# A change to a kernel

A Trainium2 kernel in raw Bass. Each change is traced through the code before it is run; then its result is given, and at the end why.

## The inputs

From the reference program:

~~~python
D_MODEL = 1024
BATCH = 1
SEQ = 256
DEPTH = 2
N_META = 16
N_EVEN = (DEPTH + 1) // 2
N_ODD = DEPTH // 2
EPS = 1e-6
CONV_CH = D_MODEL // 2
CONV_WIDTH = 31
SB_HEADS = 8
SB_HEAD_DIM = 64
SB_WIDTH = SB_HEADS * SB_HEAD_DIM
Q_BLOCK = 128
EVEN_IN = 2 * CONV_CH + 3 * SB_WIDTH
EVEN_MIX = CONV_CH + SB_WIDTH
LRU_WIDTH = 1408
LRU_BLOCKS = 16
LRU_BLOCK_DIM = LRU_WIDTH // LRU_BLOCKS
LRU_CONV_WIDTH = 4
LRU_C = 8.0
D_FF = 2688
N_EXPERTS = 8
TOP_K = 2
D_FF_EXPERT = 3584
kernel_name = 'hybrid_conv_stickbreak_rglru_moe'
_drawn_inputs = setup_inputs
def setup_inputs(seed: int = 0) -> dict:
    key = jax.random.key(seed)
    ks = list(jax.random.split(key, 40))
    D = D_MODEL
    PE, PO = N_EVEN, N_ODD
    def nrm(k, shape, scale):
        return scale * jax.random.normal(k, shape, jnp.float32)
    def gain(k, shape):
        return 1.0 + 0.05 * jax.random.normal(k, shape, jnp.float32)
    u = jax.random.uniform(ks[26], (PO, LRU_WIDTH), jnp.float32, 0.9, 0.999)
    p = u ** (1.0 / LRU_C)
    lru_lambda = jnp.log(p) - jnp.log1p(-p)
    return {
        'x': nrm(ks[0], (BATCH, SEQ, D), 1.0),
        'meta_tokens': nrm(ks[1], (N_META, D), 1.0),
        'mix_norm_even': gain(ks[2], (PE, D)),
        'w_in_even': nrm(ks[3], (PE, D, EVEN_IN), D ** -0.5),
        'conv_w': nrm(ks[4], (PE, CONV_WIDTH, CONV_CH), CONV_WIDTH ** -0.5),
        'conv_b': nrm(ks[5], (PE, CONV_CH), 0.01),
        'conv_ln_g': gain(ks[6], (PE, CONV_CH)),
        'conv_ln_b': nrm(ks[7], (PE, CONV_CH), 0.01),
        'q_norm_g': gain(ks[8], (PE, SB_HEAD_DIM)),
        'k_norm_g': gain(ks[9], (PE, SB_HEAD_DIM)),
        'w_out_even': nrm(ks[10], (PE, EVEN_MIX, D), EVEN_MIX ** -0.5),
        'ffn_norm_even': gain(ks[11], (PE, D)),
        'ffn_w_gate': nrm(ks[12], (PE, D, D_FF), D ** -0.5),
        'ffn_w_up': nrm(ks[13], (PE, D, D_FF), D ** -0.5),
        'ffn_w_down': nrm(ks[14], (PE, D_FF, D), D_FF ** -0.5),
        'mix_norm_odd': gain(ks[15], (PO, D)),
        'w_in_odd': nrm(ks[16], (PO, D, 2 * LRU_WIDTH), D ** -0.5),
        'lru_conv_w': nrm(ks[17], (PO, LRU_CONV_WIDTH, LRU_WIDTH), LRU_CONV_WIDTH ** -0.5),
        'lru_conv_b': nrm(ks[18], (PO, LRU_WIDTH), 0.01),
        'gate_r_w': nrm(ks[19], (PO, LRU_BLOCKS, LRU_BLOCK_DIM, LRU_BLOCK_DIM), LRU_BLOCK_DIM ** -0.5),
        'gate_r_b': nrm(ks[20], (PO, LRU_WIDTH), 0.01),
        'gate_i_w': nrm(ks[21], (PO, LRU_BLOCKS, LRU_BLOCK_DIM, LRU_BLOCK_DIM), LRU_BLOCK_DIM ** -0.5),
        'gate_i_b': nrm(ks[22], (PO, LRU_WIDTH), 0.01),
        'lru_lambda': lru_lambda,
        'w_out_odd': nrm(ks[23], (PO, LRU_WIDTH, D), LRU_WIDTH ** -0.5),
        'ffn_norm_odd': gain(ks[24], (PO, D)),
        'router_w': nrm(ks[25], (PO, D, N_EXPERTS), D ** -0.5),
        'moe_w_gate': nrm(ks[27], (PO, N_EXPERTS, D, D_FF_EXPERT), D ** -0.5),
        'moe_w_up': nrm(ks[28], (PO, N_EXPERTS, D, D_FF_EXPERT), D ** -0.5),
        'moe_w_down': nrm(ks[29], (PO, N_EXPERTS, D_FF_EXPERT, D), D_FF_EXPERT ** -0.5),
    }
def setup_inputs(seed=0):
    import zlib
    import numpy as np
    out = dict(_drawn_inputs(seed))
    spreads = {}
    factors = {'conv_ln_b': 3.759, 'q_norm_g': 2.806, 'gate_r_b': 31.391, 'gate_i_b': 8.0}
    for name, (base, spread) in spreads.items():
        noise = np.random.default_rng([zlib.crc32(name.encode()), seed]).standard_normal(out[name].shape)
        drawn = base * np.exp(spread * noise) if base else spread * noise
        out[name] = __import__('jax').numpy.asarray(drawn.astype(out[name].dtype))
    for name, factor in factors.items():
        out[name] = (out[name] * factor).astype(out[name].dtype)
    return out
~~~

## The kernel

This version passes the check below. Parts that the changes do not touch are left out, as marked.

~~~python
import numpy as np
import concourse.bass as bass
from concourse import mybir
from contextlib import ExitStack
F32 = mybir.dt.float32
F32R = mybir.dt.float32r
I32 = mybir.dt.int32
ALU = mybir.AluOpType
ACT = mybir.ActivationFunctionType
AX = mybir.AxisListType
D = 1024
SEQ = 256
META = 16
T = SEQ + META
KD = D // 128
# ... lines 16 to 24 left out
LRU = 1408
KL = LRU // 128
LRU_BLOCK = 88
LRU_CONV = 4
# ... lines 29 to 32 left out
assert sum(WIDTHS) == FE
# ... lines 34 to 37 left out
for _name, _n in (("mix_norm_even", KD), ("ffn_norm_even", KD), ("mix_norm_odd", KD), ("conv_w", CONV_W * CT),
                  ("conv_b", CT), ("ln_g", CT), ("ln_b", CT), ("q_g", 1), ("k_g", 1), ("lru_conv_w", LRU_CONV * KL),
                  ("lru_conv_b", KL), ("r_b", KL), ("i_b", KL), ("lam", KL), ("router", KD * NE)):
# ... lines 41 to 82 left out
def band_inputs(m):
    return [i for i in (m - 1, m, m + 1) if 0 <= i < KL]
BAND_UNITS = [[m for m in (2 * j, 2 * j + 1) if m < KL] for j in range((KL + 1) // 2)]
BAND_TILES = [(m, g, i) for ms in BAND_UNITS for m in ms for g in range(2) for i in band_inputs(m)]
def unit_table():
    units = []
    for c in range(2):
        units.append(("w_in_even", 256 * c, KD, 256))
        units.append(("w_in_even", CONV_CH + 256 * c, KD, 256))
    for c in range(4):
        units.append(("w_in_even", 2 * CONV_CH + 256 * c, KD, 256))
    units.append(("w_v", 0, KD // 2, 512))
    units.append(("w_v", KD // 2, KD // 2, 512))
    for c in range(4):
        units.append(("w_out_even", 256 * c, KD, 256))
    for c in range((KF + 1) // 2):
        w = min(256, D_FF - 256 * c)
        units.append(("ffn_w_gate", 256 * c, KD, w))
        units.append(("ffn_w_up", 256 * c, KD, w))
    for c in range(4):
# ... lines 103 to 115 stand in the diff
UNITS = unit_table()
U_CONV, U_Q, U_K, U_V, U_OUT_E = 0, 4, 6, 8, 10
# ... lines 118 to 125 stand in the diff
PRODUCTS_PER_PAIR, CONV_PER_PAIR = 12, 8
PROD = 4
RAW = 7
MOE_RAW = 14
HI = 6
WIDTH = 2048
PER_ITEM = 3 * sum(WIDTHS) * D // (128 * WIDTH)
assert PER_ITEM % MOE_RAW == 0 and PER_ITEM % HI == 0
MAX_EXTRA = 4
ITEMS = NE + MAX_EXTRA + 1
# ... lines 136 to 143 stand in the diff
    return sum(2 * n_units(x) for x in range(s)) + sum(n_units(x) for x in range(s - 1))
def u_unit(s):
    return g_unit(s) + n_units(s)
def d_unit(s):
# ... lines 148 to 154 left out
def trunk_kernel(nc, a, out):
    base = [(nc.sbuf_base + 63) // 64 * 64]
    ctx = ExitStack()
    def sb(name, shape, dt=F32):
        n = 4
        for s in shape[1:]:
            n *= s
        t = nc.alloc_sbuf_tensor_at(name, shape, dt, offset=base[0])
        base[0] += (n + 31) // 32 * 32
        return t
    with ctx:
        raw = [sb(f"raw{i}", [128, WIDTH]) for i in range(RAW)]
        base[0] -= RAW * 4 * WIDTH
# ... lines 168 to 173 left out
        top = base[0]
        h = sb("h", [128, KD, T])
        hn_top = base[0]
        hn_hi = sb("hn_hi", [128, KD, T], F32R)
        hn_lo = sb("hn_lo", [128, KD, T], F32R)
        scr = sb("scr", [128, KD, T])
        rs = sb("rs", [128, 2, T])
        phase = base[0]
        mix_hi = sb("mix_hi", [128, KD, T], F32R)
        mix_lo = sb("mix_lo", [128, KD, T], F32R)
# ... lines 184 to 194 left out
        e_end = base[0]
        base[0] = phase
# ... lines 197 to 200 left out
        f_end = base[0]
        base[0] = phase
        xb_hi = sb("xb_hi", [128, KL, T], F32R)
        xb_lo = sb("xb_lo", [128, KL, T], F32R)
        over_xb = base[0]
        gg = sb("gg", [128, KL, SEQ])
        rg = sb("rg", [128, KL, T])
        ig = sb("ig", [128, KL, T])
        xbf = sb("xbf", [128, 2, T])
# ... lines 210 to 219 stand in the diff
        acc = sb("acc", [128, 2, D])
        sel_m = sb("sel_m", [128, 2, CHUNK])
        sel_t = sb("sel_t", [128, 2 * CHUNK])
        cmpa = sb("cmpa", [128, 2 * NE, NE])
        cmpb = sb("cmpb", [128, 2 * NE, NE])
        assert base[0] <= tt_end
        base[0] = tt_end
        gain = sb("gain", [128, D])
        assert base[0] <= hn_top + 2 * 4 * KD * T
        xs = sb("xs", [128, 2, D])
        xe_hi = sb("xe_hi", [128, KD, CHUNK], F32R)
        xe_lo = sb("xe_lo", [128, KD, CHUNK], F32R)
        turn_top = base[0]
        ht_hi = sb("ht_hi", [128, 1024], F32R)
        ht_lo = sb("ht_lo", [128, 1024], F32R)
        base[0] -= 4 * 1024
        s_t = sb("s_t", [128, 8 * SMALL])
        h_t_f = sb("h_t_f", [128, 8 * SMALL])
        row_top = base[0]
# ... lines 239 to 257 left out
        m_end = base[0]
        base[0] = turn_top
        xnt = sb("xnt", [128, KD, SEQ])
        assert base[0] <= row_top
        base[0] = row_top
        sq = sb("sq", [128, D])
        base[0] = top
        silu = sb("silu", [128, 1024])
        hb = sb("hb", [128, 1024])
        assert base[0] <= hn_top
        base[0] = nc.sbuf_usable_end // 32 * 32 - 7 * 4 * WIDTH
        assert m_end <= base[0] and over_xb <= base[0] + 4 * WIDTH, (m_end, over_xb, base[0])
        over_xb_raw = sb("over_xb_raw", [128, WIDTH])
        over_gates_raw = [sb(f"over_gates_raw{i}", [128, WIDTH]) for i in range(6)]
        base[0] -= 7 * 4 * WIDTH
# ... lines 273 to 276 left out
        assert max(e_end, f_end, o_end) <= nc.sbuf_usable_end, (top, e_end, f_end, o_end, m_end)
        P = ctx.enter_context(nc.psum_tensor("P", [128, 8, 512], F32))
# ... lines 279 to 284 left out
        def sem(name):
            return ctx.enter_context(nc.semaphore(name))
# ... lines 287 to 293 left out
        turned_h, h_tok_ready = sem("turned_h"), sem("h_tok_ready")
        hi_ready = sem("hi_ready")
        lo_ready = sem("lo_ready")
        unit_used = sem("unit_used")
# ... lines 298 to 318 left out
        ffn_silu, ffn_h, ffn_hi, ffn_lo, added_f = (sem(n) for n in ("ffn_silu", "ffn_h", "ffn_hi", "ffn_lo", "added_f"))
        xb_ready, xb_hi_ready, xb_lo_ready, gelu_ready, gates_ready = (
            sem(n) for n in ("xb_ready", "xb_hi_ready", "xb_lo_ready", "gelu_ready", "gates_ready"))
# ... lines 322 to 328 stand in the diff
            sem(n) for n in ("xt_done", "xt_copied", "logits_done", "lmax_ready", "lexp_ready", "chosen_ready",
                             "slots_done", "items_ready", "head_ready"))
        sel_ready, gathered, xe_hi_ready, xe_ready = (sem(n) for n in ("sel_ready", "gathered", "xe_hi_ready", "xe_ready"))
# ... lines 332 to 339 left out
        view = {"w_in_even": km(a["w_in_even"][0]), "w_v": km(a["w_in_even"][0])[:, :, 2 * CONV_CH + 1024:EVEN_IN],
                "w_out_even": km(a["w_out_even"][0]), "ffn_w_gate": km(a["ffn_w_gate"][0]),
                "ffn_w_up": km(a["ffn_w_up"][0]), "ffn_w_down": km(a["ffn_w_down"][0]),
                "w_in_odd": km(a["w_in_odd"][0]), "w_out_odd": km(a["w_out_odd"][0])}
# ... lines 344 to 353 left out
            return UNITS[u][2] * UNITS[u][3]
        def pair(u):
            return 2 * (u % 3)
# ... lines 357 to 363 stand in the diff
            return moe_raw_lo[k % MOE_RAW][:, :]
        def by_partition(t, n):
            return t[:, 0:128 * n].rearrange("t (j p) -> t p j", p=128)
# ... lines 367 to 378 left out
        def _(sp):
            h_t = a["h_t"].rearrange("p (k t) -> p k t", k=KD)
            for c in range(2):
                sp.dma_start(h[:, 4 * c:4 * c + 4], h_t[:, 4 * c:4 * c + 4]).then_inc(h_in[c], 16)
            sp.dma_start(vec[:, :], a["vec"]).then_inc(params_in, 16)
            for u in range(U_MOE):
                if u == 2:
                    sp.dma_start(con[:, :], a["con"]).then_inc(con_in, 16)
                if u >= RAW:
                    sp.wait_ge(unit_used, u - RAW + 1)
# ... lines 389 to 395 stand in the diff
            w_down = [a["moe_w_down"][0][:, sum(WIDTHS[0:s]):sum(WIDTHS[0:s + 1]), :]
                      .rearrange("e (p j) m -> e p j m", p=128) for s in range(STEPS)]
# ... lines 398 to 404 stand in the diff
                        sp.wait_ge(unit_used, U_MOE)
                    else:
                        sp.wait_ge(unit_used, nth(i, PER_ITEM, U_MOE + k - MOE_RAW + 1))
                    sp.dma_start(moe_raw[k % MOE_RAW][:, :].rearrange("p (k m) -> p k m", k=kk), src)\
                        .then_inc(moe_full[k % MOE_RAW], 16)
                for s in range(STEPS + 1):
                    if s < STEPS:
                        f = slice(sum(WIDTHS[0:s]), sum(WIDTHS[0:s + 1]))
# ... lines 413 to 420 left out
            def expert_of(n):
                return sp.value_load(head_i[0:1, bass.ds(n, 1)], min_val=0, max_val=NE - 1)
            load_expert(0, 0, first=True)
            sp.wait_ge(head_ready, 1)
            with sp.Fori(0, (NE - 2) // 2) as p:
# ... lines 426 to 428 left out
            sp.wait_ge(head_ready, 2)
            extra = sp.value_load(head_i[0:1, 0:1], min_val=0, max_val=MAX_EXTRA)
            with sp.If(extra > 0):
                with sp.Fori(0, extra) as j:
                    load_expert(j + NE, expert_of(j + NE))
            sp.wait_ge(acc_added, 4 * extra + 4 * NE)
            sp.dma_start(out[0].rearrange("(c p) d -> p c d", p=128), acc[:, :, :]).then_inc(stored, 16)
            sp.wait_ge(stored, 16)
        @block.gpsimd
        def _(pool):
# ... lines 439 to 441 left out
            def sums(x0, x1):
                for x in range(x0, x1):
# ... lines 444 to 447 left out
                    pool.tensor_tensor(cacc[:, c, n:T], cacc[:, c, n:T], prod[:, x % PROD, 0:T - n], ALU.add)\
# ... lines 449 to 451 left out
            assert made[-2] == made[-1]
# ... lines 453 to 457 left out
            for j, ms in enumerate(BAND_UNITS):
                m0, n = ms[0], len(ms)
                pool.wait_ge(xb_lo_ready, len(BAND_UNITS))
                if j >= 1:
                    pool.wait_ge(xi_ready, j)
                pool.tensor_tensor(xbf[:, 0:n], xb_hi[:, m0:m0 + n].bitcast(F32), xb_lo[:, m0:m0 + n].bitcast(F32),
                                   ALU.add).then_inc(xi_sum, 1)
                pool.wait_ge(xi_sum, j + 1)
                pool.wait_ge(gates_ready, j + 1)
                pool.tensor_tensor(ig[:, m0:m0 + n], ig[:, m0:m0 + n], xbf[:, 0:n], ALU.mult).then_inc(xi_ready, 1)
        @block.scalar
        def _(act):
            steps = [0]
            def step(ins):
                steps[0] += 1
                ins.then_inc(act_step, 1)
                act.wait_ge(act_step, steps[0])
            def split_hi(u):
                act.wait_ge(raw_full[u % RAW], 16 * (u // RAW + 1))
                if u >= HI:
                    act.wait_ge(unit_used, u - HI + 1)
                w = unit_width(u)
                act.activation(whi[u % HI][:, 0:w], raw[u % RAW][:, 0:w], ACT.Copy).then_inc(hi_ready, 1)
# ... lines 481 to 487 left out
            def norm_high(n):
                act.wait_ge(ss_ready, n + 1)
                inverse_root(rs[:, 0], P[:, 7, 0:T], D, root_ready)
                for c in range(4):
                    act.wait_ge(nf_ready, KD * n + 2 * c + 2)
                    act.activation(hn_hi[:, 2 * c:2 * c + 2], scr[:, 2 * c:2 * c + 2], ACT.Copy).then_inc(nhi_ready, 1)
            products_at = [0]
            def products(n):
                for x in range(products_at[0], min(products_at[0] + n, 2 * CONV_W)):
# ... lines 497 to 501 left out
                    else:
                        if x - 2 >= PROD:
                            act.wait_ge(pool_conv, x - 2 - PROD + 1)
                        act.activation(prod[:, (x - 2) % PROD, 0:T - s], uin[:, c, 0:T - s], ACT.Copy, scale=w)\
                            .then_inc(prod_ready, 1)
                products_at[0] = min(products_at[0] + n, 2 * CONV_W)
            def after(u):
                if u in (1, 3):
                    act.wait_ge(unit_used, u + 1)
                    if u == 3:
                        act.wait_ge(uin_ready, 1)
                    act.activation(sg[:, :, :], P[:, pair(u):pair(u) + 2, 0:T], ACT.Sigmoid).then_inc(sig_ready, 1)
                    if u == 3:
                        act.preload_act_table_set("natural_log_exp_and_others")
                elif U_Q <= u < U_OUT_E:
                    if u < U_V:
                        dst, c = (qf if u < U_K else kf), 2 * ((u - U_Q) % 2)
                        act.wait_ge(unit_used, u + 1)
                        act.activation(dst[:, c:c + 2], P[:, pair(u):pair(u) + 2, 0:T], ACT.Copy).then_inc(qk_copied, 1)
                        c = 2 * (u - U_Q)
                        act.activation(scr[:, c:c + 2, :], P[:, pair(u):pair(u) + 2, 0:T], ACT.Square)\
                            .then_inc(qk_squared, 1)
                    if u == U_V + 1:
                        act.wait_ge(unit_used, u + 1)
                        act.activation(vf[:, 0:2], P[:, 4:6, :], ACT.Copy)
                        act.activation(vf[:, 2], P[:, 0, :], ACT.Copy).then_inc(v_copied, 1)
# ... lines 528 to 539 left out
                elif U_OUT_E <= u < U_FFN1:
# ... lines 541 to 545 left out
                elif U_FFN1 <= u < U_FFN2 and (u - U_FFN1) % 2 == 1:
                    j = (u - U_FFN1) // 2
                    n = min(2, KF - 2 * j)
                    act.wait_ge(unit_used, u)
                    if j >= 1:
                        act.wait_ge(ffn_h, j)
                    act.activation(fsg[:, 0:n], P[:, pair(u - 1):pair(u - 1) + n, 0:T], ACT.Silu).then_inc(ffn_silu, 1)
                    act.wait_ge(ffn_h, j + 1)
                    act.activation(hid_hi[:, 2 * j:2 * j + n], fh[:, 0:n], ACT.Copy).then_inc(ffn_hi, 1)
                elif U_FFN2 <= u < U_IN_O and (u - U_FFN2) % 3 == 2:
                    if u == U_FFN2 + 2:
                        act.preload_act_table_set("natural_log_exp_and_others")
                    square_pair(2, (u - U_FFN2) // 3)
                    if u == U_IN_O - 1:
                        norm_high(2)
# ... lines 561 to 581 stand in the diff
                        b = band_bank(j) + 2 * n
                        act.activation(rg[:, m], P[:, b, 0:T], ACT.Sigmoid, bias=v("r_b", m))
                        last = act.activation(ig[:, m], P[:, b + 1, 0:T], ACT.Sigmoid, bias=v("i_b", m))
                    last.then_inc(gates_ready, 1)
                    act.wait_ge(lam_ready, 1)
                    act.wait_ge(gates_ready, j + 1)
                    for m in BAND_UNITS[j]:
                        last = act.activation(tt[:, m], rg[:, m], ACT.Tanh, scale=c4[:, m:m + 1])
# ... lines 590 to 600 stand in the diff
                    act.wait_ge(zm_ready, p + 1)
                    if p >= 2:
                        act.wait_ge(l_ready, p - 1)
                    step(act.activation(lx[:, b], zm[:, b], ACT.Abs))
                    step(act.activation(lx[:, b], lx[:, b], ACT.Exp, scale=-1.0))
                    act.activation(lx[:, b], lx[:, b], ACT.Ln, bias=1.0).then_inc(ln_ready, 1)
                def high(p):
                    act.wait_ge(pv_done, p + 1)
                    act.activation(mix_hi[:, CT + p], P[:, 6 + p % 2, 0:T], ACT.Copy).then_inc(attn_hi, 1)
# ... lines 610 to 628 left out
                for c in range(CT):
# ... lines 630 to 633 left out
                    act.activation(mix_hi[:, c], uin[:, c], ACT.Copy).then_inc(ln_hi, 1)
                high(HEADS // 2 - 1)
            def decays(j0, j1):
                act.wait_ge(tanh_ready, j1)
                for j in range(j0, j1):
                    for m in BAND_UNITS[j]:
                        act.activation(rg[:, m], rg[:, m], ACT.Exp, scale=c8n[:, m:m + 1]).then_inc(decay_ready, 1)
                for ms in BAND_UNITS[j0:j1]:
                    act.activation(tt[:, ms[0]:ms[0] + len(ms)], tt[:, ms[0]:ms[0] + len(ms)], ACT.Sqrt)\
                        .then_inc(bscale_ready, 1)
            def y_high(m):
                act.wait_ge(y_ready, m + 1)
                act.activation(xb_hi[:, m, 0:SEQ], tt[:, m, META:T], ACT.Copy).then_inc(y_hi_ready, 1)
# ... lines 647 to 650 left out
                    act.wait_ge(h_in[c // 2], 16)
                square_pair(0, c)
            split_hi(0)
            norm_high(0)
# ... lines 655 to 662 stand in the diff
                act.wait_ge(unit_used, nth(i, PER_ITEM, u - HI + 1))
                act.activation(whi[u % HI][:, :], moe_raw[k % MOE_RAW][:, :], ACT.Copy).then_inc(hi_ready, 1)
            split_item_hi(0, 0)
            split_item_hi(0, 1)
            act.wait_ge(unit_used, U_MOE)
# ... lines 668 to 678 left out
            def xe_high(n, small):
# ... lines 680 to 682 left out
                act.activation(xe_hi[:, :, 0:w], x[:, :, 0:w], ACT.Copy).then_inc(xe_hi_ready, 1)
            xe_high(0, False)
            def finish(i):
                act.wait_ge(unit_used, nth(i, PER_ITEM, U_MOE + PER_ITEM))
                act.activation(ys[:, :].rearrange("p (b n) -> p b n", b=2), P[:, 4:6, :], ACT.Copy).then_inc(ys_ready, 1)
            def used(i, k):
                act.wait_ge(unit_used, nth(i, PER_ITEM, U_MOE + k + 1))
            def turn_high(i, s):
                act.wait_ge(turned, nth(i, STEPS, s + 1))
                act.activation(ht_hi[:, 0:WIDTHS[s]], turn_banks(s), ACT.Copy).then_inc(ht_hi_ready, 1)
            def sel_turned(i):
                act.wait_ge(selt_done, nth(i, 1, 1))
                act.activation(sel_t[:, :], P[:, 7, 0:2 * CHUNK], ACT.Copy).then_inc(selt_ready, 1)
# ... lines 696 to 719 left out
            def folded_high(i, s):
                act.wait_ge(h_ready, nth(i, STEPS, s + 1))
                n = WIDTHS[s] // 128
                act.activation(ht_hi[:, 0:128 * n].rearrange("p (j t) -> p j t", j=n)[:, :, 0:SMALL],
                               h_t_f[:, 0:SMALL * n].rearrange("p (j t) -> p j t", j=n), ACT.Copy).then_inc(ht_hi_ready, 1)
            def small(i, b):
                for k in range(PER_ITEM):
# ... lines 727 to 730 left out
                    for s in range(STEPS):
                        n = WIDTHS[s] // 128
                        if done == u_unit(s) - 1:
                            used(i, done)
                            act.wait_ge(turned, nth(i, STEPS, s))
                            act.activation(by_partition(silu, n), in_order(wide(0, s), n), ACT.Copy).then_inc(g_copied, 1)
# ... lines 737 to 740 left out
                        if done == u_unit(s) + n_units(s) - 1:
                            used(i, done)
                            act.wait_ge(turned, nth(i, STEPS, s))
                            act.activation(by_partition(hb, n), in_order(wide(2, s), n), ACT.Copy).then_inc(u_copied, 1)
# ... lines 745 to 761 left out
        def _(dve):
            steps = [0]
            def step(ins):
                steps[0] += 1
                ins.then_inc(dve_step, 1)
                dve.wait_ge(dve_step, steps[0])
# ... lines 768 to 772 left out
            def inverse(dst, src, n, ready, at):
                dve.tensor_scalar(dst, src, 1.0 / n, EPS, ALU.mult, ALU.add).then_inc(ready, 1)
                dve.wait_ge(ready, at + 1)
                dve.reciprocal(dst, dst).then_inc(ready, 1)
            def norm_low(n):
                g = ("mix_norm_even", "ffn_norm_even", "mix_norm_odd")[n]
                dve.wait_ge(root_ready, n + 1)
                for c in range(5):
# ... lines 781 to 784 left out
                    if c >= 1:
                        p = slice(2 * c - 2, 2 * c)
                        dve.wait_ge(nf_ready, KD * n + 2 * c)
                        dve.wait_ge(nhi_ready, 4 * n + c)
                        dve.tensor_tensor(hn_lo[:, p], scr[:, p], hn_hi[:, p].bitcast(F32), ALU.subtract)\
                            .then_inc(norm_ready, 1)
            conv_at = [0]
            def conv(n):
                for x in range(conv_at[0], min(conv_at[0] + n, 2 * CONV_W)):
                    s, c = x // 2, x % 2
                    w = v("conv_w", (CONV_W - 1 - s) * CT + c)
                    if s == 0:
                        dve.tensor_scalar(cacc[:, c], uin[:, c], w, v("conv_b", c), ALU.mult, ALU.add)\
                            .then_inc(conv_step, 1)
                    else:
                        dve.wait_ge(conv_step, x - 1)
                        dve.scalar_tensor_tensor(out=cacc[:, c, s:T], in0=uin[:, c, 0:T - s], scalar=w,
                                                 in1=cacc[:, c, s:T], op0=ALU.mult, op1=ALU.add).then_inc(conv_step, 1)
                conv_at[0] = min(conv_at[0] + n, 2 * CONV_W)
            def after(u):
                if u in (1, 3):
                    c = u // 2
                    dve.wait_ge(sig_ready, c + 1)
                    dve.tensor_tensor(uin[:, 2 * c:2 * c + 2], P[:, pair(u - 1):pair(u - 1) + 2, 0:T], sg[:, :, :],
# ... lines 809 to 811 left out
                elif U_Q <= u < U_OUT_E:
# ... lines 813 to 817 left out
                elif U_OUT_E <= u < U_FFN1:
                    m = 2 * (u - U_OUT_E)
                    dve.wait_ge(unit_used, u + 1)
                    dve.tensor_tensor(h[:, m:m + 2], P[:, pair(u):pair(u) + 2, 0:T], h[:, m:m + 2], ALU.add)\
# ... lines 822 to 825 left out
                elif U_FFN1 <= u < U_FFN2 and (u - U_FFN1) % 2 == 1:
                    j = (u - U_FFN1) // 2
                    n = min(2, KF - 2 * j)
                    dve.wait_ge(unit_used, u + 1)
# ... lines 830 to 832 left out
                    dve.tensor_tensor(fh[:, 0:n], fsg[:, 0:n], P[:, pair(u):pair(u) + n, 0:T], ALU.mult)\
# ... lines 834 to 838 left out
                elif U_FFN2 <= u < U_IN_O and (u - U_FFN2) % 3 == 2:
                    c = (u - U_FFN2) // 3
                    b = 2 * (c % 3)
                    dve.wait_ge(unit_used, u + 1)
                    dve.tensor_tensor(h[:, 2 * c:2 * c + 2], P[:, b:b + 2, 0:T], h[:, 2 * c:2 * c + 2], ALU.add)\
                        .then_inc(added_f, 1)
                    if c == 3:
# ... lines 846 to 855 stand in the diff
                for c in range(2):
                    j = 2 * (n % 2) + c
                    dve.scalar_tensor_tensor(out=x[:, j], in0=x[:, j], scalar=v(g), in1=rs[:, c],
                                             op0=ALU.mult, op1=ALU.mult).then_inc(qk_normed, 1)
            def attention():
# ... lines 861 to 870 left out
                def log_not(p):
# ... lines 872 to 876 left out
                    step(dve.scalar_tensor_tensor(out=ll[:, b], in0=zm[:, b], scalar=0.0, in1=lx[:, b],
                                                  op0=ALU.max, op1=ALU.add))
                    dve.tensor_tensor(ll[:, b], ll[:, b], both(cst("negmask")), ALU.mult).then_inc(l_ready, 1)
                def centre():
# ... lines 881 to 883 left out
                    for c in range(CT):
                        dve.scalar_tensor_tensor(out=cacc[:, c], in0=P[:, 0, 0:T], scalar=-1.0 / CONV_CH,
                                                 in1=cacc[:, c], op0=ALU.mult, op1=ALU.add).then_inc(xc_ready, 1)
# ... lines 887 to 890 left out
                for p in range(HEADS // 2):
# ... lines 892 to 898 left out
                    dve.tensor_tensor(zm[:, p % 2], P[:, 4:6, 0:NS], zm[:, p % 2], ALU.add).then_inc(wz_ready, 1)
# ... lines 900 to 917 left out
            def decay_rates():
                x, s, s2, q = (sp_t[:, n] for n in range(4))
                dve.wait_ge(lam_exp, 1)
                step(dve.tensor_scalar(s, x, 2.0, None, ALU.add))
# ... lines 922 to 925 left out
                step(dve.tensor_scalar(q, s2, 1.0 / 21, 1.0 / 19, ALU.mult, ALU.add))
                for n in terms:
# ... lines 928 to 930 left out
                    step(dve.tensor_scalar(q, q, 1.0 / n, None, ALU.add))
                step(dve.tensor_tensor(q, q, s2, ALU.mult))
                step(dve.tensor_scalar(q, q, 1.0, 8.0, ALU.add, ALU.mult))
                step(dve.tensor_tensor(q, q, s, ALU.mult))
                step(dve.tensor_scalar(s2, v("lam", 0, KL), -4.0, 0.0, ALU.mult, ALU.max))
# ... lines 936 to 942 stand in the diff
                    dve.wait_ge(xb_lo_ready, j)
                for s in range(LRU_CONV):
                    for t in range(n):
                        m = 2 * j + t
                        w = v("lru_conv_w", (LRU_CONV - 1 - s) * KL + m)
                        x = P[:, pair(u) + t, 0:T - s]
                        if s == 0:
                            ins = dve.tensor_scalar(xbf[:, t], x, w, v("lru_conv_b", m), ALU.mult, ALU.add)
                        else:
                            dve.wait_ge(xb_ready, 2 * LRU_CONV * j + n * (s - 1) + t + 1)
                            ins = dve.scalar_tensor_tensor(out=xbf[:, t, s:T], in0=x, scalar=w, in1=xbf[:, t, s:T],
                                                           op0=ALU.mult, op1=ALU.add)
                        ins.then_inc(xb_ready, 1)
                dve.wait_ge(xb_ready, 2 * LRU_CONV * j + LRU_CONV * n)
# ... lines 957 to 978 stand in the diff
                                  ALU.subtract).then_inc(y_lo_ready, 1)
            dve.wait_ge(params_in, 16)
            split_lo(0)
            norm_low(0)
# ... lines 983 to 990 stand in the diff
                dve.tensor_tensor(moe_lo(k), moe_raw[k % MOE_RAW][:, :], whi[u % HI][:, :].bitcast(F32),
                                  ALU.subtract).then_inc(lo_ready, 1)
            split_item_lo(0, 0)
            dve.wait_ge(unit_used, U_MOE)
            dve.wait_ge(h_tok_ready, 2)
            for c in range(2):
                dve.tensor_tensor(acc[:, c].rearrange("p (b n) -> p b n", b=2), P[:, 4 + 2 * c:6 + 2 * c, :],
                                  h_tok[:, c].rearrange("p (b n) -> p b n", b=2), ALU.add).then_inc(h2_ready, 1)
# ... lines 999 to 1028 left out
            step(dve.tensor_tensor(cmpa[:, :, :], cmpa[:, :, :], cmpb[:, :, :], ALU.add))
            step(dve.tensor_reduce(rank[:, :, :].rearrange("p c e -> p (c e)"), cmpa[:, :, :], AX.X, ALU.add))
# ... lines 1031 to 1033 left out
            step(dve.scalar_tensor_tensor(out=pos[:, :, :], in0=P[:, 1, 0:2 * NE].rearrange("p (c e) -> p c e", c=2),
                                          scalar=1.0, in1=chosen[:, :, :], op0=ALU.add, op1=ALU.mult))
            step(dve.tensor_scalar(pos[:, :, :], pos[:, :, :], -1.0, None, ALU.add))
# ... lines 1037 to 1039 left out
            def gate_table():
                dve.wait_ge(lexp_ready, 2)
                step(dve.tensor_tensor(ex[:, :, :], ex[:, :, :], chosen[:, :, :], ALU.mult))
                step(dve.tensor_reduce(st[:, 12:14], ex[:, :, :], AX.X, ALU.add))
# ... lines 1044 to 1048 left out
            def order_experts():
                n = tmp8[:, 0]
                step(dve.tensor_tensor(n, count[:, :], cst("first"), ALU.add))
# ... lines 1052 to 1057 left out
                step(dve.tensor_tensor(cmpa[:, 0:NE], cmpa[:, 0:NE], cmpb[:, 0:NE], ALU.add))
                step(dve.tensor_reduce(over[:, :], cmpa[:, 0:NE], AX.X, ALU.add))
                step(dve.tensor_scalar(cap[:, :], over[:, :], LARGE - 0.5, float(CHUNK - SMALL), ALU.is_lt, ALU.mult))
                dve.tensor_scalar(cap[:, :], cap[:, :], float(SMALL), None, ALU.add)
# ... lines 1062 to 1118 left out
            def finish_add(i):
                for n in range(4):
# ... lines 1121 to 1123 left out
                    dve.scalar_tensor_tensor(out=part, in0=P[:, scatter_bank(n), :],
                                             scalar=item_gate[:, c, bass.ds(nth(i, 1, 0), 1)], in1=part,
                                             op0=ALU.mult, op1=ALU.add).then_inc(acc_added, 1)
# ... lines 1127 to 1133 left out
            def large(i, first, next_small):
                for k in range(PER_ITEM):
# ... lines 1136 to 1150 left out
                    for s in range(STEPS):
                        if s >= 1 and done == u_unit(s) - 1:
                            turn_low(i, s - 1)
                        if done == u_unit(s) + n_units(s) - 1:
                            dve.wait_ge(unit_used, nth(i, PER_ITEM, U_MOE + done + 1))
# ... lines 1156 to 1206 left out
        def _(pe):
# ... lines 1208 to 1212 left out
            def features(u, x_hi, x_lo, bank, k0=0, start=True, stop=True, cols=slice(0, T), norm=None):
                k, w = UNITS[u][2], UNITS[u][3]
                pe.wait_ge(lo_ready, u + 1)
                n = cols.stop - cols.start
                for m in range(w // 128):
                    for kk in range(k):
                        at = kk * w + m * 128
                        if norm is not None and m == 0 and kk % 2 == 0:
                            pe.wait_ge(norm_ready, 4 * norm + kk // 2 + 1)
                        last = three(P[:, bank + m, 0:n], whi[u % HI][:, at:at + 128], lo(u)[:, at:at + 128],
                                     x_hi[:, k0 + kk, cols], x_lo[:, k0 + kk, cols], start and kk == 0,
                                     stop and kk == k - 1)
                last.then_inc(unit_used, 1)
# ... lines 1226 to 1254 left out
            for u in (U_V, U_V + 1):
# ... lines 1256 to 1263 left out
                last.then_inc(unit_used, 1)
# ... lines 1265 to 1290 left out
            def values(p):
                pe.wait_ge(w_ready, p + 1)
                if p >= 2:
                    pe.wait_ge(attn_lo, p - 1)
                for hd in range(2):
                    r = slice(HD * hd, HD * hd + HD)
                    for c in range(3):
                        last = pe.matmul(P[r, 6 + p % 2, QSTART[c]:T], vf[:, c, HD * (2 * p + hd):HD * (2 * p + hd + 1)],
                                         ww[:, p % 2, hd, QOFF[c]:QOFF[c] + QCOUNT[c]], start=c == 0, stop=c == 2)
                last.then_inc(pv_done, 1)
# ... lines 1301 to 1314 left out
            for p in range(HEADS // 2 + 1):
# ... lines 1316 to 1323 left out
                if p >= 1:
                    values(p - 1)
            pe.wait_ge(ln_lo, CT)
            pe.wait_ge(attn_lo, CT)
            for u in range(U_OUT_E, U_FFN1):
                if u == U_OUT_E + 3:
                    pe.wait_ge(added_e, 1)
                features(u, mix_hi, mix_lo, pair(u))
# ... lines 1332 to 1334 left out
            for u in range(U_FFN1, U_FFN2):
# ... lines 1336 to 1338 left out
                features(u, hn_hi, hn_lo, pair(u), norm=1 if u == U_FFN1 else None)
            for u in range(U_FFN2, U_IN_O):
# ... lines 1341 to 1347 left out
                features(u, hid_hi, hid_lo, 2 * (c % 3), k0=8 * part, start=part == 0, stop=part == 2)
# ... lines 1349 to 1351 left out
            def turn_residual(c):
                if c >= 1:
                    pe.wait_ge(h_tok_ready, c)
                for k in range(KD):
                    last = pe.matmul(P[:, 6 + k // 4, 128 * (k % 4):128 * (k % 4) + 128],
                                     h[:, k, META + 128 * c:META + 128 * c + 128], cst("ident"), is_transpose=True,
                                     start=True, stop=True)
# ... lines 1359 to 1380 stand in the diff
                        near = band_inputs(m)
                        for x in near:
                            last = three(P[:, band_bank(j) + 2 * n + g, 0:T], whi[u % HI][:, at:at + 128],
                                         lo(u)[:, at:at + 128], xb_hi[:, x], xb_lo[:, x],
# ... lines 1385 to 1391 stand in the diff
                    m = 2 * (u - U_OUT_O) + kk
                    pe.wait_ge(y_lo_ready, m + 1)
                    for c in range(2):
                        for half in range(2):
                            at = D * kk + 512 * half
                            last = three(P[:, 4 + 2 * c + half, :], whi[u % HI][:, at:at + 512],
                                         lo(u)[:, at:at + 512], xb_hi[:, m, 128 * c:128 * c + 128],
                                         xb_lo[:, m, 128 * c:128 * c + 128], m == 0, m == KL - 1, weights_move=True)
                last.then_inc(unit_used, 1)
# ... lines 1401 to 1410 left out
            for c in range(2):
                for k in range(KD):
                    last = pe.matmul(P[:, 0, NE * c:NE * c + NE], xnt[:, k, 128 * c:128 * c + 128],
                                     v("router", NE * k, NE), start=k == 0, stop=k == KD - 1)
# ... lines 1415 to 1422 left out
            def gather(i):
                pe.wait_ge(sel_ready, nth(i, 1, 1))
                for k in range(KD):
# ... lines 1426 to 1445 left out
            def large_in(i, unit, s, bank):
                kk_n = KD // n_units(s)
                for q in range(n_units(s)):
                    w_hi, w_lo = taken(i, unit + q)
                    for kk in range(kk_n):
                        k = kk_n * q + kk
                        for o in range(WIDTHS[s] // 512):
                            w = slice(WIDTHS[s] * kk + 512 * o, WIDTHS[s] * kk + 512 * o + 512)
                            last = three(P[:, bank + o, :], w_hi[:, w], w_lo[:, w], xe_hi[:, k], xe_lo[:, k],
                                         k == 0, k == KD - 1, weights_move=True)
                    last.then_inc(unit_used, 1)
            def turn(i, s):
# ... lines 1458 to 1460 left out
                elif s < STEPS - 1:
# ... lines 1462 to 1466 left out
            def large_down(i, s):
                pe.wait_ge(ht_ready, nth(i, STEPS, s + 1))
                for q in range(n_units(s)):
# ... lines 1470 to 1478 left out
                    last.then_inc(unit_used, 1)
# ... lines 1480 to 1501 left out
            def small_in(i, unit, s, bank, between=None):
                kk_n = KD // n_units(s)
                for q in range(n_units(s)):
# ... lines 1505 to 1512 left out
                    last.then_inc(unit_used, 1)
# ... lines 1514 to 1525 left out
            def small_down(i, s):
                pe.wait_ge(ht_ready, nth(i, STEPS, s + 1))
                for q in range(n_units(s)):
# ... lines 1529 to 1535 left out
                    last.then_inc(unit_used, 1)
# ... lines 1537 to 1616 left out
~~~

## The check

Each version is built for the chip and then run in the instruction-level simulator with its race detector on. The run must end, and the outputs must be finite and agree with the reference within bounds. A version can fail by a data race, a semaphore race, a deadlock, NaN or inf, wrong values, a read of memory that it has not written, or a refusal by the build. The simulator fills memory that was never written with NaN and refuses most reads of bytes that still belong to an earlier tile.

## Change 1, to the kernel above

~~~diff
--- before.py
+++ after.py
@@ -103,13 +103,14 @@
         for k0 in range(0, KF, 8):
             units.append(("ffn_w_down", (256 * c, k0), min(8, KF - k0), 256))
     for c in range((KL + 1) // 2):
-        for base in (LRU, 0):
-            units.append(("w_in_odd", base + 256 * c, KD, min(256, LRU - 256 * c)))
+        units.append(("w_in_odd", LRU + 256 * c, KD, min(256, LRU - 256 * c)))
     at = 0
     for ms in BAND_UNITS:
         n = sum(2 * len(band_inputs(m)) for m in ms)
         units.append(("band", at, n, 128))
         at += n
+    for c in range((KL + 1) // 2):
+        units.append(("w_in_odd", 256 * c, KD, min(256, LRU - 256 * c)))
     for k0 in range(0, KL, 2):
         units.append(("w_out_odd", k0, min(2, KL - k0), D))
     return units
@@ -118,8 +119,9 @@
 U_FFN1 = 14
 U_FFN2 = U_FFN1 + 2 * ((KF + 1) // 2)
 U_IN_O = U_FFN2 + 12
-U_BAND = U_IN_O + 2 * ((KL + 1) // 2)
-U_OUT_O = U_BAND + len(BAND_UNITS)
+U_BAND = U_IN_O + (KL + 1) // 2
+U_GELU = U_BAND + len(BAND_UNITS)
+U_OUT_O = U_GELU + (KL + 1) // 2
 U_MOE = U_OUT_O + (KL + 1) // 2
 assert U_MOE == len(UNITS)
 PRODUCTS_PER_UNIT, CONV_PER_UNIT = 7, 7
@@ -136,8 +138,10 @@
 LAG = 3
 READY = 4
 RECUR_SPLIT = 3
-RECUR_AT = {U_BAND + 3: (0, 1), U_BAND + 4: (2, 3), U_BAND + 5: (4,), U_OUT_O: (5, 6, 7), U_OUT_O + 1: (8, 9, 10)}
-assert [m for ms in RECUR_AT.values() for m in ms] == list(range(KL))
+SCAN_AT = {U_BAND + 3: (0, 1), U_BAND + 4: (2, 3), U_BAND + 5: (4, 5), U_GELU + 1: (6, 7), U_GELU + 2: (8, 9),
+           U_GELU + 3: (10,)}
+assert [m for ms in SCAN_AT.values() for m in ms] == list(range(KL))
+AHEAD = 4
 def n_units(s):
     return WIDTHS[s] * D // (128 * WIDTH)
 def g_unit(s):
@@ -210,10 +214,9 @@
         c4 = sb("c4", [128, KL])
         c8n = sb("c8n", [128, KL])
         sp_t = sb("sp_t", [128, 4, KL])
+        tt = sb("tt", [128, KL, T])
         o_end = base[0]
-        base[0] = hn_top
-        tt = sb("tt", [128, KL, T])
-        tt_end = base[0]
+        tt_end = hn_top + 4 * KL * T
         base[0] = hn_top + 2 * 4 * KD * T
         h_tok = sb("h_tok", [128, 2, D])
         base[0] = top + 4 * KD * T
@@ -322,7 +325,7 @@
         lam_exp, lam_ready = sem("lam_exp"), sem("lam_ready")
         tanh_ready, decay_ready, bscale_ready, xi_sum, xi_ready = (
             sem(n) for n in ("tanh_ready", "decay_ready", "bscale_ready", "xi_sum", "xi_ready"))
-        y_ready, y_hi_ready, y_lo_ready = sem("y_ready"), sem("y_hi_ready"), sem("y_lo_ready")
+        scanned, y_ready, y_hi_ready, y_lo_ready = sem("scanned"), sem("y_ready"), sem("y_hi_ready"), sem("y_lo_ready")
         h2_ready, h2_sq, h2_inv, h2_root, xs_ready = (
             sem(n) for n in ("h2_ready", "h2_sq", "h2_inv", "h2_root", "xs_ready"))
         xt_done, xt_copied, logits_done, lmax_ready, lexp_ready, chosen_ready, slots_done, items_ready, head_ready = (
@@ -357,7 +360,11 @@
         def both(x):
             return x.unsqueeze(1).to_broadcast([128, 2, NS])
         def band_bank(j):
-            return 4 * ((j + 1) % 2)
+            return 4 * (j % 2)
+        def gelu_bank(n):
+            return 2 * (n % 3) if n < 5 else 0
+        def afters(u):
+            return u - (2 if u < U_BAND else AHEAD)
         def lo(u):
             return raw_lo[u % RAW][:, :]
         def moe_lo(k):
@@ -389,7 +396,7 @@
                 k, w = UNITS[u][2], UNITS[u][3]
                 sp.dma_start(raw[u % RAW][:, 0:k * w].rearrange("p (k m) -> p k m", k=k), unit_source(u))\
                     .then_inc(raw_full[u % RAW], 16)
-            sp.wait_ge(unit_used, U_BAND)
+            sp.wait_ge(unit_used, U_OUT_O)
             sp.dma_start(gain[:, :], a["gain"].to_broadcast([128, D])).then_inc(gain_in, 16)
             w_gate = a["moe_w_gate"][0].rearrange("e (k p) f -> e p k f", p=128)
             w_up = a["moe_w_up"][0].rearrange("e (k p) f -> e p k f", p=128)
@@ -398,7 +405,7 @@
             def load_expert(i, e, first=False):
                 def load(k, src, kk):
                     if first and k < 6:
-                        sp.wait_ge(y_ready, KL)
+                        sp.wait_ge(y_lo_ready, KL)
                     elif first and k < MOE_RAW - 1:
                         sp.wait_ge(unit_used, U_MOE + (k - 6) - RAW + 1)
                     elif first and k == MOE_RAW - 1:
@@ -561,21 +568,16 @@
                         step(act.activation(sp_t[:, 0], v("lam", 0, KL), ACT.Abs))
                         act.activation(sp_t[:, 0], sp_t[:, 0], ACT.Exp, scale=-1.0).then_inc(lam_exp, 1)
                 elif U_IN_O <= u < U_BAND:
-                    if u - U_IN_O in (3, 6):
-                        c = (u - U_IN_O) // 3 - 1
+                    j = u - U_IN_O
+                    if j in (3, 5):
+                        c = (j - 3) // 2
                         act.wait_ge(turned_h, c + 1)
                         act.activation(h_tok[:, c].rearrange("p (b n) -> p b n", b=2), P[:, 6:8, :], ACT.Copy)\
                             .then_inc(h_tok_ready, 1)
-                    j = (u - U_IN_O) // 2
                     n = min(2, KL - 2 * j)
-                    if (u - U_IN_O) % 2 == 0:
-                        act.wait_ge(xb_ready, (j + 1) * LRU_CONV * 2 if n == 2 else KL * LRU_CONV)
-                        act.activation(xb_hi[:, 2 * j:2 * j + n], xbf[:, 0:n], ACT.Copy).then_inc(xb_hi_ready, 1)
-                    else:
-                        act.wait_ge(unit_used, u + 1)
-                        act.activation(gg[:, 2 * j:2 * j + n], P[:, pair(u):pair(u) + n, 0:SEQ], ACT.Gelu_apprx_tanh)\
-                            .then_inc(gelu_ready, 1)
-                elif U_BAND <= u < U_OUT_O:
+                    act.wait_ge(xb_ready, (j + 1) * LRU_CONV * 2 if n == 2 else KL * LRU_CONV)
+                    act.activation(xb_hi[:, 2 * j:2 * j + n], xbf[:, 0:n], ACT.Copy).then_inc(xb_hi_ready, 1)
+                elif U_BAND <= u < U_GELU:
                     j = u - U_BAND
                     act.wait_ge(unit_used, u + 1)
                     for n, m in enumerate(BAND_UNITS[j]):
@@ -590,11 +592,18 @@
                     last.then_inc(tanh_ready, 1)
                     if j == RECUR_SPLIT - 1:
                         decays(0, RECUR_SPLIT)
-                if u == U_OUT_O:
-                    decays(RECUR_SPLIT, len(BAND_UNITS))
-                if u in RECUR_AT:
-                    for m in RECUR_AT[u]:
-                        y_high(m)
+                    if j == len(BAND_UNITS) - 1:
+                        decays(RECUR_SPLIT, len(BAND_UNITS))
+                elif U_GELU <= u <= U_OUT_O:
+                    g = u - U_GELU
+                    if u < U_OUT_O:
+                        n = min(2, KL - 2 * g)
+                        act.wait_ge(unit_used, u + 1)
+                        act.activation(gg[:, 2 * g:2 * g + n], P[:, gelu_bank(g):gelu_bank(g) + n, 0:SEQ],
+                                       ACT.Gelu_apprx_tanh).then_inc(gelu_ready, 1)
+                    if g >= 1:
+                        for m in BAND_UNITS[g - 1]:
+                            y_high(m)
             def attention():
                 def log_part(p):
                     b = p % 2
@@ -655,8 +664,8 @@
             for u in range(U_MOE):
                 if u >= 1:
                     split_hi(u)
-                if u >= 2:
-                    after(u - 2)
+                for d in range(max(0, afters(u - 1) + 1), afters(u) + 1):
+                    after(d)
             def split_item_hi(i, k):
                 u = U_MOE + k
                 act.wait_ge(moe_full[k % MOE_RAW], nth(i, 16 * (PER_ITEM // MOE_RAW), 16 * (k // MOE_RAW + 1)))
@@ -846,10 +855,18 @@
                         dve.wait_ge(added_f, 4)
                         norm_low(2)
                         decay_rates()
-                elif U_IN_O <= u < U_BAND and (u - U_IN_O) % 2 == 0:
+                elif U_IN_O <= u < U_BAND:
                     lru_conv(u)
-                elif u in RECUR_AT:
-                    recurrence(RECUR_AT[u])
+                else:
+                    g = u - U_GELU
+                    if 0 <= g < len(BAND_UNITS):
+                        for m in BAND_UNITS[g]:
+                            gated(m)
+                    if 1 <= g <= len(BAND_UNITS):
+                        for m in BAND_UNITS[g - 1]:
+                            y_low(m)
+                    for m in SCAN_AT.get(u, ()):
+                        scan(m)
             def qk_norm(n):
                 x, g = (qf, "q_g") if n < 2 else (kf, "k_g")
                 dve.wait_ge(qk_root, n + 1)
@@ -936,7 +953,7 @@
                 step(dve.tensor_tensor(c4[:, :], q, s2, ALU.add))
                 dve.tensor_scalar(c8n[:, :], c4[:, :], -2.0, None, ALU.mult).then_inc(lam_ready, 1)
             def lru_conv(u):
-                j = (u - U_IN_O) // 2
+                j = u - U_IN_O
                 n = min(2, KL - 2 * j)
                 dve.wait_ge(unit_used, u + 1)
                 if j >= 1:
@@ -957,22 +974,18 @@
                 dve.wait_ge(xb_hi_ready, j + 1)
                 dve.tensor_tensor(xb_lo[:, 2 * j:2 * j + n], xbf[:, 0:n], xb_hi[:, 2 * j:2 * j + n].bitcast(F32),
                                   ALU.subtract).then_inc(xb_lo_ready, 1)
-            def recurrence(tiles):
-                for m in tiles:
-                    dve.wait_ge(xi_ready, m // 2 + 1)
-                    dve.wait_ge(decay_ready, m + 1)
-                    dve.wait_ge(bscale_ready, m // 2 + 1)
-                    step(dve.scalar_tensor_tensor(out=tt[:, m], in0=rg[:, m], scalar=1.0, in1=tt[:, m],
-                                                  op0=ALU.add, op1=ALU.mult))
-                    step(dve.tensor_tensor(ig[:, m], ig[:, m], tt[:, m], ALU.mult))
-                    step(dve.tensor_tensor_scan(tt[:, m], rg[:, m], ig[:, m], 0.0, ALU.mult, ALU.add))
-                    if m == 0:
-                        dve.wait_ge(gelu_ready, (KL + 1) // 2)
-                    dve.tensor_tensor(tt[:, m, META:T], tt[:, m, META:T], gg[:, m], ALU.mult).then_inc(y_ready, 1)
-                    if m >= 1:
-                        y_low(m - 1)
-                if KL - 1 in tiles:
-                    y_low(KL - 1)
+            def scan(m):
+                dve.wait_ge(xi_ready, m // 2 + 1)
+                dve.wait_ge(decay_ready, m + 1)
+                dve.wait_ge(bscale_ready, m // 2 + 1)
+                step(dve.scalar_tensor_tensor(out=tt[:, m], in0=rg[:, m], scalar=1.0, in1=tt[:, m],
+                                              op0=ALU.add, op1=ALU.mult))
+                step(dve.tensor_tensor(ig[:, m], ig[:, m], tt[:, m], ALU.mult))
+                dve.tensor_tensor_scan(tt[:, m], rg[:, m], ig[:, m], 0.0, ALU.mult, ALU.add).then_inc(scanned, 1)
+            def gated(m):
+                dve.wait_ge(scanned, m + 1)
+                dve.wait_ge(gelu_ready, m // 2 + 1)
+                dve.tensor_tensor(tt[:, m, META:T], tt[:, m, META:T], gg[:, m], ALU.mult).then_inc(y_ready, 1)
             def y_low(m):
                 dve.wait_ge(y_hi_ready, m + 1)
                 dve.tensor_tensor(xb_lo[:, m, 0:SEQ], tt[:, m, META:T], xb_hi[:, m, 0:SEQ].bitcast(F32),
@@ -983,8 +996,8 @@
             for u in range(U_MOE):
                 if u >= 1:
                     split_lo(u)
-                if u >= 2:
-                    after(u - 2)
+                for d in range(max(0, afters(u - 1) + 1), afters(u) + 1):
+                    after(d)
             def split_item_lo(i, k):
                 u = U_MOE + k
                 dve.wait_ge(hi_ready, nth(i, PER_ITEM, u + 1))
@@ -1359,22 +1372,22 @@
                 last.then_inc(turned_h, 1)
             for u in range(U_IN_O, U_BAND):
                 n = u - U_IN_O
-                if n in (3, 6):
-                    turn_residual(n // 3 - 1)
+                if n in (3, 5):
+                    turn_residual((n - 3) // 2)
                 if n >= 3:
-                    pe.wait_ge(gelu_ready if (n - 3) % 2 else xb_lo_ready, (n - 3) // 2 + 1)
-                if n % 2 == 0:
-                    features(u, hn_hi, hn_lo, pair(u), norm=2 if n == 0 else None)
+                    pe.wait_ge(xb_ready, 2 * LRU_CONV * (n - 2))
+                features(u, hn_hi, hn_lo, pair(u), norm=2 if n == 0 else None)
+            for u in range(U_BAND, U_GELU):
+                j = u - U_BAND
+                if j == 0:
+                    pe.wait_ge(xb_ready, 2 * LRU_CONV * (len(BAND_UNITS) - 1))
+                elif j == 1:
+                    pe.wait_ge(xb_ready, LRU_CONV * KL)
+                    pe.wait_ge(h_tok_ready, 2)
                 else:
-                    features(u, hn_hi, hn_lo, pair(u), cols=slice(META, T))
-            pe.wait_ge(gelu_ready, (KL + 1) // 2)
-            pe.wait_ge(h_tok_ready, 2)
-            for u in range(U_BAND, U_OUT_O):
-                j = u - U_BAND
-                pe.wait_ge(xb_lo_ready, 2 if j == 0 else (KL + 1) // 2)
+                    pe.wait_ge(gates_ready, j - 1)
+                pe.wait_ge(xb_lo_ready, min(j + 2, len(BAND_UNITS)))
                 pe.wait_ge(lo_ready, u + 1)
-                if j >= 2:
-                    pe.wait_ge(gates_ready, j - 1)
                 at = 0
                 for n, m in enumerate(BAND_UNITS[j]):
                     for g in range(2):
@@ -1385,7 +1398,14 @@
                                          x == near[0], x == near[-1])
                             at += 128
                 last.then_inc(unit_used, 1)
-            pe.wait_ge(gates_ready, len(BAND_UNITS) - 1)
+            for u in range(U_GELU, U_OUT_O):
+                n = u - U_GELU
+                if n < 3:
+                    pe.wait_ge(gates_ready, len(BAND_UNITS) - (1 if n < 2 else 0))
+                else:
+                    pe.wait_ge(gelu_ready, n - 2 if n < 5 else 4)
+                features(u, hn_hi, hn_lo, gelu_bank(n), cols=slice(META, T))
+            pe.wait_ge(gelu_ready, 3)
             for u in range(U_OUT_O, U_MOE):
                 pe.wait_ge(lo_ready, u + 1)
                 for kk in range(UNITS[u][2]):
~~~

### Trace

1. The hunks, in order.
- `unit_table`: six LRU-half `w_in_odd` units, then six band units, then six gelu units, then `w_out_odd`.
- Unit constants: KL = 11 gives six units per group. U_FFN2 = 14 + 22 = 36, U_IN_O = 48, U_BAND = 54, U_GELU = 60, U_OUT_O = 66, U_MOE = 72.
- `SCAN_AT` replaces `RECUR_AT`; AHEAD = 4.
- `tt` moves from `hn_top` to the end of the odd phase; `tt_end` keeps its value.
- New semaphore `scanned`.
- `band_bank` becomes 4*(j%2); `gelu_bank` and `afters` are new.
- sync: the gain load waits for U_OUT_O, and the first expert loads wait on `y_lo_ready`.
- ACT `after`: h_tok copies at j = 3 and 5, xb_hi for each of the six units, decays, then gelu and y_high.
- ACT and DVE main loops: `after(u - 2)` becomes a loop over `afters`.
- DVE: `recurrence` is split into `scan` and `gated`, with `y_low` called separately.
- PE: new order and waits for the projections, bands and gelu units.

2. Unit count. The old layout was 12 + 6 + 6 units after 48, the new one 6 + 6 + 6 + 6; both end at 72, so `assert U_MOE == len(UNITS)` holds. `SCAN_AT` lists 0 to 10 in order, so its assert holds.

3. Space. With T = 272 an eight-tile buffer has 8704 bytes and an eleven-tile one 11968. `phase` = top + 4*8704 + 2176 = top + 36992. xb_hi and xb_lo reach `over_xb` = top + 60928. gg (11264), rg and ig (23936), xbf (2176), c4, c8n and sp_t (64 + 64 + 192) reach top + 98624, and `tt` brings `o_end` to top + 110592. The assert on `over_xb` in the earlier version needs top + 60928 <= end - 49152, that is top + 110080 <= end (up to rounding). The new `o_end` needs 512 bytes more than that assert alone. The sizes below `top` include omitted lines (168 to 173), so the full total cannot be formed. No refusal follows from the printed lines.

4. Does the first expert load overwrite the moved `tt`? The wait `sp.wait_ge(y_lo_ready, KL)` comes after the last DVE read of tt, and each y_low waits on `y_hi_ready`, which is after ACT's read. Gain lies at `tt_end`, in the old hn region; the last hn reader is gelu unit 65, and `wait_ge(unit_used, U_OUT_O)` requires 66 units. Both are covered.

5. Run `for d in range(max(0, afters(u - 1) + 1), afters(u) + 1)` around the boundary, where `afters(u)` is u - 2 below 54 and u - 4 from 54.
- u = 52: afters(51) = 49, afters(52) = 50, so d = 50.
- u = 53: afters(52) = 50, afters(53) = 51, so d = 51.
- u = 54: range(52, 51) is empty.
- u = 55: afters(54) = 50, afters(55) = 51, so range(51, 52) gives d = 51 again.
- u = 56: d = 52. u = 71: d = 67.
Nothing is skipped, and the last useful call, 66, is reached at u = 70. But the lag drops from 51 to 50 and climbs back, so `after(51)` is called twice, on ACT and on DVE alike. Does anything in `after` guard against a second call? The conv part of the even phase keeps positions such as `conv_at`; the branches for U_IN_O do not.

6. Second `after(51)` on DVE: `lru_conv(51)`, j = 3, n = 2. By the end of the first call `xb_ready` has 32. On the second call the first two tensor_scalar instructions write xbf[:, 0] and xbf[:, 1]. The s = 1 instruction waits for `xb_ready` >= 2*4*3 + 0 + 0 + 1 = 25, met since the first call. It then reads xbf[:, 0] in place with nothing ordering it after the rewrite. The Trainium skill's Vector engine page says that a same-engine read after write is not safe by program order or by the DRAIN. All later s steps have thresholds up to 32, equally stale. This is an unordered read after write on SBUF.

7. Second `after(51)` on ACT. It waits `turned_h` >= 1, an old value, and copies P banks 6 and 7 into h_tok[:, 0] again. PE's `turn_residual(1)` at n = 5 (u = 53) waits for `h_tok_ready` >= 1, met by the first copy, and transposes into banks 6 and 7. ACT gets to the repeated copy through `split_hi(55)`, which asks only `unit_used` >= 50. Nothing orders the PE write with this ACT read, so those banks can collide. The repeated copy also brings `h_tok_ready` to 2 before chunk 1 is copied. ACT then waits `xb_ready` >= 32, also old, and reads xbf[:, 0:2] while DVE may be rewriting it.

8. Effect on the later counts. The second lru_conv raises `xb_ready` to 40. PE before band 0 waits `2 * LRU_CONV * (len(BAND_UNITS) - 1)` = 40, intended to cover the conv of unit 52. Unit 52 left its result in pair(52) = 2*(52%3) = banks 2 and 3. Band 0 (banks 0 to 3: m = 0 uses 0 and 1, m = 1 uses 2 and 3) can now write them before or during lru_conv(52), which DVE reaches only at u = 56. `xb_lo_ready` >= 2 and `lo_ready` >= 55 do not hold PE back either: `split_lo(54)` precedes that conv. So a PSUM data race occurs there as well, and it would also give wrong xb tiles.

9. Does the duplicate block before it races? `unit_used` >= 52 and `xb_lo_ready` >= 3 are already met, and `xb_hi_ready` >= 4 was reached in the first call. Extra increments only release later waits early, so no starved wait appears. The line `dve.wait_ge(xb_hi_ready, j + 1)` thus lets the second subtraction run regardless of the repeated ACT copy of xb_hi, another unordered pair.

10. Remaining places. gelu banks are 0, 2, 4, 0, 2, 0. Bands 4 and 5 use 0 to 3 and, for m = 10 alone, 4 and 5. Gelu 0 and 1 wait `gates_ready` >= 5, gelu 2 waits for 6, and gelu 3 and 4 wait for gelu 0 and 1 to be read. Gelu 5 waits for 4. For w_out, banks 4 to 7 need gelu 2, covered by `gelu_ready` >= 3. These hold. In the new `scan`, each dependent step waits, and `gated` waits for `scanned` and `gelu_ready`; `y_high` for BAND_UNITS[g-1] follows `gated` of the same tiles, with no cycle between ACT and DVE.

11. Weighing. The duplicated `after(51)` occurs on every schedule, because it is fixed when the Python loops are unrolled. The earliest certain effect is a data race: stale `xb_ready` thresholds leave xbf's rewrite and read unordered on DVE and against ACT, and bank 6/7 and bank 2/3 accesses follow. Wrong values would be the consequence, but a run with the race detector is expected to stop at the race. A build refusal from the 512 bytes of step 3 is possible but unsupported. The forecast is a data race.

Verdict before the run: it fails with a data race (chance of passing: 4 in 100).

### Result

The version failed with a data race.

~~~text
PsumBankConflict: PSUM bank conflict (core 0): Activation READ(P) and the earlier PE WRITE(P) both use PSUM bank 6, partitions 0-31, and nothing orders them: the earlier instruction is PE instruction #2548 and engine Activation is only synchronized with PE instructions through #2496.
Prior Instruction I-8345 :  PE Matmult out=[dt.float32@P_set+3456:[[4096, 128], [1, 128]]] in=[dt.float32@con_69_set:[[1648, 128], [1, 128]], dt.float32@h_73_set+960:[[2176, 128], [1, 128]]] start_tensor_calc=True stop_tensor_calc=True is_transpose=True tile_size=(128, 128) tile_position=(0, 0) 
Current Instruction I-2238 : ACT Activation wait:S[turned_h]>=1 out=[dt.float32@h_tok_105_set:[[2048, 128], [1, 1024]]] in=[dt.float32@P_set+3072:[[4096, 128], [1, 1024]], 0, 1, 0] func=ActivationFunctionType.Copy  update:S[h_tok_ready]++1
~~~

## Trying a fix

Steps 5 and 7 found this. Here PE instruction #2548 is likely a `turn_residual(1)` transpose into bank 6, and the ACT read waiting `turned_h` >= 1 the repeated `after(51)`. `afters` must never fall; holding it at 51 for u = 54 and 55 mends both loops.

~~~diff
--- before.py
+++ after.py
@@ -365,5 +365,5 @@
             return 2 * (n % 3) if n < 5 else 0
         def afters(u):
-            return u - (2 if u < U_BAND else AHEAD)
+            return min(u - 2, max(U_BAND - 3, u - AHEAD))
         def lo(u):
             return raw_lo[u % RAW][:, :]
~~~

`afters` now gives 51 for u = 53, 54 and 55, then 52, so each call is made once, on ACT and DVE, and up to 67. The count of 40 in `xb_ready` again means unit 52. Band 0 waits for that conv, made at u = 56, whose split needs only unit 50 used, so no cycle shows. The build accepted the space. A fault in the moved `tt` or left-out lines remains the main risk. Chance of passing: 87 in 100.

The patched version passed the check.

The run confirms that the build and the simulator accept the patched version; it was not run on a chip. The patch cures the fault: each deferred call up to 67 is made once, on ACT and DVE alike. It gives up nothing of the change, since `after(52)` still comes at u = 56 with the lag of 4. The two loop ranges could have been mended instead, by a start that never falls back.

## Why change 1 failed

The deciding rule comes from the message and the Trainium skill's page on PSUM: two engines on one bank and quadrant at once raise PSUM_COLLISION, and the reader mostly gets wrong data. Nothing orders the pair, so the fault can occur on a chip too (not run). Before the change both loops called `after(u - 2)`, whose argument rises by one each trip, so each call was made once.

The trace in hindsight. The forecast of a data race was right. Step 5 decided it, and step 7 named the reported pair. The message settles what the try called likely: the PE instruction reads `h` at offset 960 = 3*272 + 16 + 128, which is k = 3 and c = 1 in `turn_residual`, and it writes bank 6 from column 384. The first copy comes before that write, because `turn_residual(1)` waits for `h_tok_ready` >= 1, so the unordered read is the repeated one.

Step 5 is false in "the lag drops from 51 to 50": 51 and 50 are values of `afters`, the index of the deferred call. The lag itself rises from 2 to 4, and that is why the index falls back.

Step 6 is false in "All later s steps have thresholds up to 32": the highest is 24 + 2*2 + 1 + 1 = 30, and 32 is the closing wait. The staleness stands.

Step 11 put the `xbf` race first; the run reported bank 6 first. The further faults of steps 6, 8 and 9 were not reported. The patched version lacks them, since `after(51)` runs once and 40 on `xb_ready` again means the conv of unit 52.

Step 3 rested on left-out lines 168 to 173. The patched version leaves the allocation unchanged and passed, which settles the 512 bytes.

To carry over. When a software-pipelined loop changes its lag partway, list the deferred calls for each trip across the switch and check that each runs exactly once. A repeated call passes its monotone semaphore waits on old counts and adds increments that release later waits early.
